# A change to a kernel

A Trainium2 kernel in raw Bass. Each change is traced through the code before it is run; then its result is given, and at the end why.

## The inputs

From the reference program:

~~~python
D_MODEL = 1024
BATCH = 1
SEQ = 1024
DEPTH = 1
CONV_WIDTH = D_MODEL // 2
RWKV_WIDTH = D_MODEL - CONV_WIDTH
RWKV_HEAD = 64
RWKV_HEADS = RWKV_WIDTH // RWKV_HEAD
CONV_K = 31
DECAY_LORA = 64
A_LORA = 64
GATE_LORA = 160
D_FF = 2816
FFN_CONV_K = 3
N_RWKV_IN = 3 * RWKV_WIDTH + DECAY_LORA + A_LORA + GATE_LORA
N_IN = 2 * CONV_WIDTH + N_RWKV_IN
RWKV_SPLITS = (RWKV_WIDTH, 2 * RWKV_WIDTH, 3 * RWKV_WIDTH,
               3 * RWKV_WIDTH + DECAY_LORA, 3 * RWKV_WIDTH + DECAY_LORA + A_LORA)
RMS_EPS = 1e-6
LN_EPS = 1e-5
LNX_EPS = 64e-5
DEPTH_2 = 2
HEAD_DIM = 64
ATTN_WIDTH = D_MODEL
N_Q_HEADS = ATTN_WIDTH // HEAD_DIM
N_KV_HEADS = N_Q_HEADS // 4
Q_PER_KV = N_Q_HEADS // N_KV_HEADS
KV_WIDTH = N_KV_HEADS * HEAD_DIM
WINDOW = 128
ATTN_BLOCK = 128
D_INNER = D_MODEL
SSM_HEAD_DIM = 64
N_SSM_HEADS = D_INNER // SSM_HEAD_DIM
N_SSM_GROUPS = 2
SSM_HEADS_PER_GROUP = N_SSM_HEADS // N_SSM_GROUPS
D_STATE = 128
CONV_WIDTH_2 = 4
CHUNK = 128
RMS_EPS_2 = 1e-5
def setup_inputs(seed=0):
    out = dict(first_inputs(seed))
    for name, value in second_inputs(seed + 1).items():
        if name != "x":
            out[name + "_2"] = value
    return out
def setup_inputs(seed=0):
    import zlib
    import numpy as np
    out = dict(_drawn_inputs(seed))
    spreads = {}
    factors = {'mix_post_g': 3.131,
     'conv_dw_b': 6.601,
     'conv_ln_g': 3.947,
     'conv_ln_b': 8.0,
     'w2': 4.409,
     'k_k': 4.347,
     'k_a': 3.777,
     'lnx_g': 5.781,
     'lnx_b': 8.0,
     'ffn_pre_g': 2.762,
     'ffn_post_g': 3.897,
     'ffn_dw_b': 6.919,
     'conv_b_2': 5.768,
     'd_skip_2': 2.752,
     'ssm_norm_w_2': 8.0,
     'sinks_2': 5.386}
    for name, (base, spread) in spreads.items():
        noise = np.random.default_rng([zlib.crc32(name.encode()), seed]).standard_normal(out[name].shape)
        drawn = base * np.exp(spread * noise) if base else spread * noise
        out[name] = __import__('jax').numpy.asarray(drawn.astype(out[name].dtype))
    for name, factor in factors.items():
        out[name] = (out[name] * factor).astype(out[name].dtype)
    return out
~~~

## The kernel

This version passes the check below. Parts that the changes do not touch are left out, as marked.

~~~python
from collections import namedtuple
from contextlib import ExitStack
import numpy as np
import concourse.bass as bass
from concourse import mybir
F32 = mybir.dt.float32
F32R = mybir.dt.float32r
ACT = mybir.ActivationFunctionType
ALU = mybir.AluOpType
AX = mybir.AxisListType.X
P = 128
T = 1024
D = 1024
TT = T // P
KT = D // P
NH = T // 2
CW = 512
CT = CW // P
CONV_K = 31
CPAD = CONV_K - 1
HD = 64
RH = CW // HD
LORA = 64
GLORA = 160
CH = 64
BLK = 16
D_FF = 2816
FT = D_FF // P
# ... lines 29 to 33 left out
DI = 1024
SH = DI // HD
# ... lines 36 to 57 left out
CONSTS = {}
# ... lines 59 to 84 left out
def alloc(m, ctx, name, shape, dtype=F32):
    m.tensors += 1
    return ctx.enter_context(m.nc.sbuf_tensor(f"{name}_sb{m.tensors}", shape, dtype))
# ... lines 88 to 90 left out
        self.ctx = ExitStack()
        self.tensors = 0
        self.phases = 0
        self.used = []
# ... lines 95 to 97 left out
    m.PS = m.ctx.enter_context(nc.psum_tensor("PS", [P, 8, 512], F32))
# ... lines 99 to 110 left out
        self.eng, self.sem, self.n = eng, sem, 0
# ... lines 112 to 115 left out
def phase(m, names):
    m.phases += 1
    handles = [m.nc.alloc_semaphore(f"{n}_{m.phases}") for n in names.split()]
    m.used += handles
    return namedtuple("Signals", names)(*handles)
def recycle(m):
    m.nc.clear_and_free_semaphores(m.used)
    m.used = []
    m.nc.all_engine_barrier()
class AdaColumns:
    signals = "w_in0 w_in1 used columns biased"
    def __init__(self, m, s, sub, slots, bank, width=512):
        self.m, self.s, self.sub, self.slots, self.bank, self.width = m, s, sub, slots, bank, width
        self.blocks = 2 * D // width
    def load(self, sp, b):
        if b >= 2:
            sp.wait_ge(self.s.used, b - 1)
        at = 3 * D * self.sub + b * self.width
        sp.dma_start(self.slots[b % 2], self.m.t.ada_w[:, at:at + self.width].rearrange("(k p) n -> p k n", p=P)
                     ).then_inc((self.s.w_in0, self.s.w_in1)[b % 2], 16)
    def products(self, pe, b):
        pe.wait_ge((self.s.w_in0, self.s.w_in1)[b % 2], 16 * (b // 2 + 1))
        for j in range(self.width // P):
            at = b * (self.width // P) + j
# ... lines 140 to 146 left out
        both = m.small[:, 32:32 + 2 * KT]
# ... lines 148 to 156 left out
class NormedIn:
# ... lines 158 to 165 left out
        self.rstd, self.eps = m.small[:, TT:2 * TT], m.small[:, 2 * TT:2 * TT + 1]
        self.sums = m.small[:, 0:TT]
    def at(self, n):
# ... lines 169 to 253 left out
def in_projection(m, MIX, RKVQ, LO, HH, HL, h):
    nc, t, PS = m.nc, m.t, m.PS
    with ExitStack() as ctx:
# ... lines 257 to 269 left out
        N = len(jobs)
# ... lines 271 to 276 left out
        pair = lambda n: n % 4
# ... lines 278 to 286 left out
        def _(sp):
            h.sync(sp)
            for n, job in enumerate(jobs):
                if n >= 2:
                    sp.wait_ge(s.split, n - 1)
                at, w = column[job[0]] + job[1] * P, width(job)
# ... lines 293 to 317 left out
        def _(act):
            h.scalar(act)
            act.wait_ge(s.om, 1)
            for n, (kind, i) in enumerate(jobs):
# ... lines 322 to 329 left out
                else:
                    r = rows((kind, i))
                    nc.scalar.activation(LO[0:r, i], bank2(m, pair(n), r), ACT.Identity,
                                         scale=om[0:r, 12 + i:13 + i]).then_inc(s.part, 1)
# ... lines 334 to 338 left out
        def _(dve):
            v = nc.vector
            h.vector(dve)
            v.tensor_scalar(om[:], m.col("mu", 0, 15), -1.0, 1.0, ALU.mult, ALU.add).then_inc(s.om, 1)
# ... lines 343 to 355 left out
            for n, (kind, i) in enumerate(jobs):
# ... lines 357 to 365 left out
                elif kind in ("rkv", "lora"):
                    at = i if kind == "rkv" else 12 + i
                    r = rows((kind, i))
                    dst = (RKVQ if kind == "rkv" else LO)[0:r, i, 1:T]
                    dve.wait_ge(s.part, shifts.index((kind, i)) + 1)
# ... lines 371 to 377 left out
def conv_branch(m, MIX, GM, room, rows):
    nc, t, PS = m.nc, m.t, m.PS
    with ExitStack() as ctx:
# ... lines 381 to 387 left out
        eps = m.small[:, 0:1]
# ... lines 389 to 398 left out
        def _(pool):
            for i, g in enumerate((t.mix_post_g, t.ffn_post_g)):
                pool.dma_start(rows[:, i, 0], t.ada_b[:, (3 * i + 2) * D:(3 * i + 3) * D].to_broadcast([P, D])
                               ).then_inc(s.rows_in, 16)
                pool.dma_start(rows[:, i, 1], g.to_broadcast([P, D])).then_inc(s.rows_in, 16)
# ... lines 404 to 425 left out
        def _(act):
# ... lines 427 to 432 left out
            act.wait_ge(s.eps, 1)
            nc.scalar.activation(rstd[:], bank2(m, 1), ACT.Sqrt, scale=1.0 / CW, bias=eps).then_inc(s.root, 1)
# ... lines 435 to 439 left out
        def _(dve):
            nc.vector.memset(eps, LN_EPS).then_inc(s.eps, 1)
# ... lines 442 to 447 left out
            dve.wait_ge(s.root, 1)
            nc.vector.reciprocal(rstd[:], rstd[:]).then_inc(s.chain, 1)
            dve.wait_ge(s.chain, 1)
            for q in range(CT):
                nc.vector.tensor_tensor(MIX[:, q], MIX[:, q], rstd[:], ALU.mult).then_inc(s.out, 1)
            dve.wait_ge(s.rows_in, 64)
            for i in range(2):
                dve.wait_ge(s.gate_used, 2 * i + 2)
                nc.vector.tensor_tensor(GM[:, i], bank2(m, 3), rows[:, i, 0], ALU.add).then_inc(s.gate_free, 1)
                dve.wait_ge(s.gate_free, i + 1)
                nc.vector.tensor_tensor(GM[:, i], GM[:, i], rows[:, i, 1], ALU.mult).then_inc(s.gain, 1)
def rwkv_operands(m, RKVQ, LO, G2, A, CS, PC, bonus):
    nc, t, PS = m.nc, m.t, m.PS
    with ExitStack() as ctx:
# ... lines 462 to 487 left out
        def _(pe):
            for q in range(CT):
                pe.wait_ge(s.sq, q + 1)
                if q >= 2:
                    pe.wait_ge(s.root, q - 1)
# ... lines 493 to 499 left out
            pe.wait_ge(s.root, CT)
# ... lines 501 to 510 left out
            for q in range(CT):
# ... lines 512 to 515 left out
                last.then_inc(s.bonus, 1)
# ... lines 517 to 519 left out
        def _(act):
            for q in range(CT + 1):
# ... lines 522 to 525 left out
                if q:
# ... lines 527 to 529 left out
                    nc.scalar.activation(nrm[:, (q - 1) % 2], bank2(m, 2 * ((q - 1) % 2)), ACT.Sqrt).then_inc(s.root, 1)
# ... lines 531 to 544 left out
        def _(dve):
# ... lines 546 to 550 left out
            for q in range(CT):
                v.tensor_scalar(Q(q), K(q), m.col("k_k", q), None, ALU.mult)
                dve.wait_ge(s.root, q + 1)
# ... lines 554 to 557 left out
            for q in range(CT):
                dve.wait_ge(s.sig, 2 * q + 2)
                if q >= 2:
                    dve.wait_ge(s.bonus, q - 1)
# ... lines 562 to 564 left out
            for q in range(CT):
                d = tmp[:, q % 2]
                if q < 2:
                    dve.wait_ge(s.bonus, q + 3)
# ... lines 569 to 579 left out
                v.tensor_tensor(K(q), K(q), ex[:, 1], ALU.mult)
                dve.wait_ge(s.e3, q + 1)
                v.tensor_copy(PC[:, q], ex[:, 2, CH - 1::CH])
                v.tensor_tensor(R(q), R(q), ex[:, 2], ALU.mult).then_inc(s.e3_used, 1)
            v.tensor_copy(bonus[:], PS[:, 7, 0:TT * RH])
            ada.finish(dve)
def rwkv_recurrence(m, RKVQ, A, PC, LO, G2, bonus):
    nc, t, PS = m.nc, m.t, m.PS
    with ExitStack() as ctx:
        tok = m.HT[:, 4:8].rearrange("p (g a) (b c) -> p g (a b) c", g=2, b=2)
        BR = alloc(m, ctx, "b_products", [P, 2, RH, 2, CH])
        GR = alloc(m, ctx, "k_products", [P, 2, RH, 2, CH])
        N2 = alloc(m, ctx, "n_parts", [P, 2, 2 * RH * CH])
        P2 = alloc(m, ctx, "power2", [P, 2, 2 * RH * CH])
# ... lines 594 to 600 stand in the diff
        ND, NE = (square_of(N2[:])[:, :, i] for i in range(2))
        ZZ, WU, XR = wide_of(N2[:]), wide_of(P2[:]), wide_of(P4[:])
        PW2, PW4 = square_of(P2[:]), square_of(P4[:])
# ... lines 604 to 650 stand in the diff
        every = [(f, par, 4 * par + f, 2 * f + par) for f in range(CT) for par in range(2)]
        half = lambda c: slice(c * CH, (c + 1) * CH)
        feat = lambda par: slice(par * HD, (par + 1) * HD)
        hcol = lambda h: slice(h * HD, (h + 1) * HD)
        @block.sync
        def _(sp):
            sp.dma_start(LNX[:, 0], t.lnx_g.to_broadcast([P, CW])).then_inc(s.rows_in, 16)
            sp.dma_start(LNX[:, 1], t.lnx_b.to_broadcast([P, CW])).then_inc(s.rows_in, 16)
# ... lines 659 to 669 stand in the diff
                        b, at = (bank, i * CH) if width == CH else (bank + par, f * width)
                        last = pe.matmul(PS[half(c), b, at:at + width], left[half(c), i], right[half(c), i],
                                         start=start and (width == CH or f == 0), stop=stop, skip_group_check=check)
                return last
            for k, g, name, eng, banks in plan:
                key = (k, g, name)
                if name == "Y":
                    continue
                for other in before[key]:
                    empty(pe, other)
                b0 = banks[0]
                cols = unit_cols(k)
                chunk = lambda c: slice(k * P + c * CH, k * P + (c + 1) * CH)
                v, nb, kn, q = (tok[:, g, i] for i in range(4))
                if name in ("TRa", "TRb"):
                    if name == "TRa" and k >= 2:
                        pe.wait_ge(s.bonus, k - 1)
# ... lines 687 to 711 left out
                elif name == "AP1":
                    empty(pe, (k, g, "SQ1a"))
                    pe.wait_ge(s.ib, k + 1)
# ... lines 715 to 751 left out
                    empty(pe, (k, g, "Z"))
                    last = by_chunk(b0, FT_[:, g], ZZ[:, g], P, False, False, True)
                elif name == "H2":
                    empty(pe, (k, g, "H1"))
                    empty(pe, (k, g, "F2"))
                    last = by_chunk(b0, FQ[:, g], ZZ[:, g], P, False, True, True)
                elif name == "MT":
                    empty(pe, (k, g, "H2"))
                    for f, par, i, h in every:
                        for c in range(2):
                            last = pe.matmul(PS[feat(par), b0 + c, f * HD:(f + 1) * HD], WU[half(c), g, i, 0:HD],
                                             nb[half(c), hcol(h)], start=True, stop=True)
                elif name == "ZT":
                    for f, par, i, h in every:
# ... lines 766 to 799 stand in the diff
                elif name == "YT":
                    pe.wait_ge(s.y_ready, k + 1)
                    for f in range(CT):
                        last = pe.transpose(PS[:, b0, f * P:(f + 1) * P], Yk(k)[:, f], m.const("ident"))
                last.then_inc(s.pe, 1)
        @block.scalar
        def _(act):
            def square(k):
                empty(act, (k, k % 2, "Y"))
                nc.scalar.activation(Y2k(k), Yk(k), ACT.Square).then_inc(s.squared, 1)
            def root(k):
                act.wait_ge(s.varied, k + 1)
                nc.scalar.activation(st[:, k % 2, 1], st[:, k % 2, 1], ACT.Sqrt, scale=1.0 / HD, bias=m.small[:, 0:1]
                                     ).then_inc(s.rooted, 1)
            both = lambda b0: PS[:, b0:b0 + 2, :].rearrange("p a c -> p (a c)")
            def turned(key, b0):
                act.wait_ge(s.pe, filled[key])
                nc.scalar.copy(MIX_Y[:, :, unit_cols(key[0])], PS[:, b0, :].rearrange("p (q c) -> p q c", q=CT)
                               ).then_inc(s.act, 1)
            for k, g, name, eng, banks in plan[:-2]:
                if eng != "act":
                    continue
                key, b0 = (k, g, name), banks[0]
# ... lines 823 to 825 left out
                act.wait_ge(s.pe, filled[key])
                B = PS[:, b0, :]
# ... lines 828 to 831 left out
                elif name == "GV":
                    act.wait_ge(s.act, emptied[(k, g, "TRb")][1])
                    for par in range(2):
                        nc.scalar.copy(XR[:, g, 4 * par:4 * par + 4, 0:HD], tok[:, g, 3].rearrange(
                            "p (f a c) -> p a f c", f=CT, a=2)[:, par])
                    ins = nc.scalar.copy(XR[:, g, :, HD:P], B.rearrange("p (h c) -> p h c", h=RH))
                elif name == "GT":
                    ins = nc.scalar.copy(GTk(k), B.rearrange("p (q c) -> p q c", q=CT))
                elif name == "Z":
                    ins = nc.scalar.copy(flat(ZZ[:, g]), both(b0))
                elif name == "H2":
                    ins = nc.scalar.copy(flat(WU[:, g]), both(b0))
                elif name == "FR":
                    ins = nc.scalar.copy(FT_[:, g], B.rearrange("p (h c) -> p h c", h=RH))
                else:
                    out = {"SQ1b": PW2[:, g, 1], "SQ2b": PW4[:, g, 1], "SQ3": P8[:, g]}[name]
                    ins = nc.scalar.copy(flat(out), B)
# ... lines 849 to 860 stand in the diff
        def _(pool):
            def gain(k):
                y, rows = Yk(k), lambda i: LNX[:, i].rearrange("p (q c) -> p q c", q=CT)
                pool.wait_ge(s.normed, k + 1)
                nc.gpsimd.tensor_tensor(y, y, rows(0), ALU.mult).then_inc(s.gained, 1)
                pool.wait_ge(s.gained, 3 * k + 1)
                nc.gpsimd.tensor_tensor(y, y, rows(1), ALU.add).then_inc(s.gained, 1)
                pool.wait_ge(s.gained, 3 * k + 2)
                pool.wait_ge(s.bonus, k + 1)
# ... lines 870 to 893 stand in the diff
            v = nc.vector
            v.memset(m.small[:, 0:1], LNX_EPS).then_inc(s.eps, 1)
            v.memset(S[:], 0.0).then_inc(s.init, 1)
            heads = lambda ap: ap.rearrange("p f (a c) -> p f a c", a=2)
            of_bank = lambda ap: ap.rearrange("p (f a c) -> p f a c", f=CT, a=2)
            stat = lambda k, i: st[:, k % 2, i].rearrange("p (f a) -> p f a", a=2)
            wide = lambda ap: ap.unsqueeze(3).to_broadcast([P, CT, 2, HD])
            def mask(name, n=1):
                at = CONSTS[name][0]
                return m.consts[:, at:at + n * CH].unsqueeze(1).to_broadcast([P, RH, n * CH])
            def y_variance(k):
                dve.wait_ge(s.squared, k + 1)
                v.tensor_reduce(stat(k, 1), heads(Y2k(k)), AX, ALU.add).then_inc(s.varied, 1)
            def y_normed(k):
                dve.wait_ge(s.rooted, k + 1)
                do(v.reciprocal(st[:, k % 2, 2], st[:, k % 2, 1]))
                v.tensor_tensor(heads(Yk(k)), heads(Yk(k)), wide(stat(k, 2)), ALU.mult).then_inc(s.normed, 1)
            def y_gated(k):
# ... lines 912 to 918 stand in the diff
                key, b0 = (k, g, name), banks[0]
                dve.wait_ge(s.pe, filled[key])
                B = PS[:, b0, :]
                both = flat(PS[:, b0:b0 + len(banks), :])
                by_head = lambda ap: ap.rearrange("p (h c) -> p h c", h=RH)
                two = PS[:, b0:b0 + len(banks), 0:CT * CH].rearrange("p a (f c) -> p a f c", f=CT)
                if name in ("PB", "PG"):
                    out, names = (BR, "incl_up") if name == "PB" else (GR, "incl_up_2")
                    ins = v.tensor_tensor(out[:, g].rearrange("p h a c -> p h (a c)"), by_head(both), mask(names, 2),
                                          ALU.mult)
                elif name == "N":
                    quads = lambda ap: ap.rearrange("p (a f) c -> p a f c", a=2)
                    v.tensor_tensor(quads(ND[:, g]), two, quads(mask("diag_low")), ALU.mult)
                    ins = v.tensor_tensor(quads(NE[:, g]), two, quads(mask("off_low")), ALU.mult)
                elif name in ("SQ1a", "SQ2a"):
                    ins = v.tensor_copy(flat((PW2 if name == "SQ1a" else PW4)[:, g, 0]), B)
                elif name in ("AP1", "AP2", "AP3"):
                    ins = v.tensor_tensor(flat(IB[:, g]), flat(IB[:, g]), B, ALU.add)
                elif name == "FF":
                    ins = v.tensor_copy(FF[:, g], by_head(B))
                elif name == "F2":
                    ins = v.tensor_copy(flat(FQ[:, g]), B)
                elif name == "H1":
                    ins = v.tensor_copy(flat(ZZ[:, g]), both)
                elif name == "MT":
                    ident = m.const("ident_heads").unsqueeze(1).unsqueeze(1).to_broadcast([P, 2, CT, HD])
                    ins = v.tensor_tensor(MT[:, g], two, ident, ALU.add)
                elif name == "ZT":
                    r = RKVQ[:, 0:CT, unit_cols(k)].rearrange("p f (a c) -> p a f c", a=2)
# ... lines 948 to 954 stand in the diff
                    do(v.tensor_scalar(st[:, g, 0], st[:, g, 0], 1.0 / HD, None, ALU.mult))
                    ins = v.tensor_tensor(heads(Yk(k)), of_bank(B), wide(stat(k, 0)), ALU.subtract)
# ... lines 957 to 965 stand in the diff
        W = alloc(m, ctx, "w_out", [P, KT, D])
        tmp = alloc(m, ctx, "scaled", [P, 2, D])
        junk = alloc(m, ctx, "junk", [P, D])
        s = phase(m, "w_in0 w_in1 x_in eps prod rooted ps_free chain done stored")
        block = ctx.enter_context(nc.Block())
        ss, rstd, eps = m.small[:, 0:TT], m.small[:, TT:2 * TT], m.small[:, 2 * TT:2 * TT + 1]
        @block.sync
        def _(sp):
            for half, sem in enumerate((s.w_in0, s.w_in1)):
                cols = slice(half * NH, (half + 1) * NH)
                sp.dma_start(W[:, :, cols], w[:, cols].rearrange("(k p) n -> p k n", p=P)).then_inc(sem, 16)
            sp.dma_start(X[:], t.x.rearrange("(k p) n -> p k n", p=P)).then_inc(s.x_in, 16)
            for k in range(TT):
                sp.wait_ge(s.done, 2 * k + 2)
# ... lines 980 to 994 left out
        def _(act):
            act.wait_ge(s.eps, 1)
            for k in range(TT):
                act.wait_ge(s.prod, k + 1)
                nc.scalar.activation(junk[:], bank2(m, k % 4), ACT.Square, accum_out=ss[:, k:k + 1]
                                     ).then_inc(s.chain, 1)
                act.wait_ge(s.chain, k + 1)
                nc.scalar.activation(rstd[:, k:k + 1], ss[:, k:k + 1], ACT.Sqrt, scale=1.0 / D, bias=eps
                                     ).then_inc(s.rooted, 1)
        @block.vector
        def _(dve):
            v = nc.vector
            v.memset(eps, RMS_EPS).then_inc(s.eps, 1)
            dve.wait_ge(s.x_in, 16)
            for k in range(TT):
                dve.wait_ge(s.rooted, k + 1)
                v.reciprocal(rstd[:, k:k + 1], rstd[:, k:k + 1]).then_inc(s.done, 1)
                dve.wait_ge(s.done, 2 * k + 1)
# ... lines 1013 to 1015 left out
                v.tensor_tensor(X[:, k], X[:, k], tmp[:, k % 2], ALU.add).then_inc(s.done, 1)
def up_projection(m, MID, HH, HL, h):
    nc, t, PS = m.nc, m.t, m.PS
    with ExitStack() as ctx:
# ... lines 1020 to 1022 left out
        Z = alloc(m, ctx, "z", [P, 2, T])
# ... lines 1024 to 1028 left out
        def _(sp):
            h.sync(sp)
            sp.sem_inc(s.raw_free, 2)
            with sp.Fori(0, FT // 2) as i:
                at = [[sp.snap(i * 2 * P + j * P + c * D_FF) for c in range(2)] for j in range(2)]
# ... lines 1034 to 1065 left out
        def _(act):
            h.scalar(act)
            with act.Fori(0, FT // 2) as i:
                for j in range(2):
# ... lines 1070 to 1077 left out
                    nc.scalar.activation(Z[:, 0], Z[:, 0], ACT.Silu).then_inc(s.silu, 1)
        @block.vector
        def _(dve):
# ... lines 1081 to 1084 left out
            with dve.Fori(0, FT // 2) as i:
                for j in range(2):
                    for c in range(2):
                        n = 2 * j + c
                        dve.wait_ge(s.tap2, i * 4 + n + 1)
                        for tap in (1, 2):
# ... lines 1091 to 1094 left out
                            if tap == 1:
                                ins.then_inc(s.chain, 1)
                                dve.wait_ge(s.chain, i * 4 + n + 1)
# ... lines 1098 to 1100 left out
                    v.tensor_tensor(MID[:, bass.ds(i * 2 + j, 1), :].rearrange("p a b -> p (a b)"), Z[:, 0],
                                    Z[:, 1], ALU.mult).then_inc(s.mid, 1)
def down_projection(m, MID, GM, src, dst):
    nc, t, PS = m.nc, m.t, m.PS
    with ExitStack() as ctx:
        F = alloc(m, ctx, "f", [P, TT, D])
        X = alloc(m, ctx, "x_tokens", [P, TT, D])
# ... lines 1108 to 1115 left out
        ss, rstd, eps = m.small[:, 0:2 * TT], m.small[:, 2 * TT:3 * TT], m.small[:, 3 * TT:3 * TT + 1]
        steps = [(half, q) for half in range(2) for q in range(FT)]
# ... lines 1118 to 1131 left out
        def _(pool):
            for i in range(len(steps)):
                pool.wait_ge(raw_in[i % 2], 16 * (i // 2 + 1))
                if i >= 2:
                    pool.wait_ge(s.used, i - 1)
# ... lines 1137 to 1140 left out
            for k in range(TT):
                pool.wait_ge(s.scaled, k + 1)
                nc.gpsimd.tensor_tensor(X[:, k], X[:, k], F[:, k], ALU.add).then_inc(s.out, 1)
        @block.tensor
        def _(pe):
            for i, (half, q) in enumerate(steps):
# ... lines 1147 to 1157 left out
                if q < FT - 1:
                    last.then_inc(s.used, 1)
                else:
                    pe.wait_ge(s.prod, TT * (half + 1))
                    pe.sem_inc(s.used, 1)
        @block.scalar
        def _(act):
            act.wait_ge(s.eps, 1)
# ... lines 1166 to 1170 left out
            for i, (half, q) in enumerate(steps):
                if i == FT:
                    move(0)
                if i >= 2:
                    act.wait_ge(s.used, i - 1)
                nc.scalar.copy(MH[:, i % 2], MID[:, q]).then_inc(s.high, 1)
            move(1)
            for k in range(TT):
# ... lines 1179 to 1183 left out
                nc.scalar.activation(rstd[:, k:k + 1], ss[:, k:k + 1], ACT.Sqrt, scale=1.0 / D, bias=eps
                                     ).then_inc(s.rooted, 1)
        @block.vector
        def _(dve):
            do = Chain(dve, s.chain)
            v = nc.vector
            v.memset(eps, RMS_EPS).then_inc(s.eps, 1)
# ... lines 1191 to 1193 left out
            for k in range(TT):
                dve.wait_ge(s.rooted, k + 1)
# ... lines 1196 to 1198 left out
class TurnedIn:
# ... lines 1200 to 1203 left out
    def at(self, n):
# ... lines 1205 to 1231 left out
class StepSizes:
# ... lines 1233 to 1238 left out
        self.sums, self.ends = m.PS[:, 0, 0:TT * SH], m.PS[:, 2, 0:TT * SH]
# ... lines 1240 to 1261 left out
    def vector(self, dve):
# ... lines 1263 to 1266 left out
        every = lambda row: row.unsqueeze(1).to_broadcast([P, TT, SH])
# ... lines 1268 to 1292 left out
def projections_and_attention(m, layer, w, sinks, HH, HL, x, step, attn_d, xbc_d, gate_d):
    nc, t, PS = m.nc, m.t, m.PS
    G4 = 4
    with ExitStack() as ctx:
# ... lines 1297 to 1316 left out
        N = len(units)
# ... lines 1318 to 1331 left out
        before = {job: sum(o[0] in ("xbc", "zs") for o in staged[:j] if slot[o] == slot[job])
# ... lines 1333 to 1340 left out
        pair = lambda n: 2 + n % 2
        @block.sync
        def _(sp):
# ... lines 1344 to 1346 left out
            for n, (kind, i) in enumerate(jobs):
                if n >= 3:
                    sp.wait_ge(s.split, n - 2)
                at = column[kind] + i * P
# ... lines 1351 to 1362 left out
        def _(pe):
# ... lines 1364 to 1376 left out
            def scores(u):
                g, nb = units[u]
# ... lines 1379 to 1384 left out
                for i in range(G4):
                    at, b = (i // 2) * 2 * P, HD * (i % 2)
# ... lines 1387 to 1391 left out
            def turn(u):
                g, nb = units[u]
                pe.wait_ge(s.probs, u + 1)
                for a in range(2):
# ... lines 1396 to 1398 left out
                    for i in range(G4):
                        at = ((i % 2) * 2 + i // 2) * P
# ... lines 1401 to 1403 left out
            def out(u):
                g, nb = units[u]
                pe.wait_ge(s.moved0, u + 1)
                pe.wait_ge(s.moved1, u + 1)
                for odd in range(2):
                    for a in range(1 if nb == 0 else 0, 2):
                        last = pe.matmul(PS[odd * HD:(odd + 1) * HD, 2 * (u % 2), 0:2 * P],
                                         V[:, nb - 1 + a, g * HD:(g + 1) * HD],
                                         PT[:, u % 2, a, odd * 2 * P:(odd + 1) * 2 * P],
                                         start=a == 0 or nb == 0, stop=a == 1)
                last.then_inc(s.outed, 1)
# ... lines 1415 to 1450 left out
        def _(pool):
# ... lines 1452 to 1460 left out
            for u in range(N):
                g, nb = units[u]
# ... lines 1463 to 1469 left out
        def _(act):
# ... lines 1471 to 1518 left out
            def exps(u):
                g, nb = units[u]
# ... lines 1521 to 1564 left out
        def _(dve):
            do = Chain(dve, s.chain)
            v = nc.vector
            def bias(u):
                g, nb = units[u]
# ... lines 1570 to 1574 left out
                for i in range(G4):
                    h, at = G4 * g + i, (i // 2) * 2 * P
# ... lines 1577 to 1606 left out
            def gate(u):
                g, nb = units[u]
# ... lines 1609 to 1628 left out
def state_space(m, d_skip, xbc_d, gate_d, DT, DA, NA, EI, DE, CD):
    nc, t, PS, HT = m.nc, m.t, m.PS, m.HT
    BF16 = mybir.dt.bfloat16
    GW = DI // SG
    with ExitStack() as ctx:
# ... lines 1634 to 1641 left out
        Y = alloc(m, ctx, "y", [P, 2, DI])
        tmp = alloc(m, ctx, "y_tmp", [P, DI])
        BC = alloc(m, ctx, "b_and_cb", [P, 512])
        S = alloc(m, ctx, "state", [P, DI])
        DS = alloc(m, ctx, "skip_rows", [P, SH])
        eps = m.small[:, 0:1]
# ... lines 1648 to 1651 left out
        order = [("B", "act", 7, 1), ("R0", "act", 4, 1), ("X", "act", 0, 2), ("R1", "act", 5, 1),
                 ("R2", "act", 4, 1), ("R3", "act", 5, 1), ("G", "dve", 0, 2),
                 ("YO", "dve", 2, 2), ("ST", "dve", 6, 2), ("SS", "act", 4, 1), ("YD", "dve", 0, 2)]
        plan = [(c - (name in ("G", "SS")), name, eng, bank, n) for c in range(TT) for name, eng, bank, n in order
                if name not in ("G", "SS") or c]
        plan += [(TT - 1, "G", "dve", 0, 2), (TT - 1, "SS", "act", 4, 1)]
        count, filled, emptied, before, last_in = {"act": 0, "dve": 0}, {}, {}, {}, {}
        for i, (c, name, eng, bank, n) in enumerate(plan):
# ... lines 1660 to 1664 left out
        def empty(eng, key):
            who, n = emptied[key]
            eng.wait_ge(s.act if who == "act" else s.dve, n)
# ... lines 1668 to 1676 left out
        def _(pe):
            pe.wait_ge(s.masks, 3)
            pe.wait_ge(s.x_in0, 16)
            for c, name, eng, bank, n in plan:
# ... lines 1681 to 1684 left out
                B = PS[:, bank, :]
# ... lines 1686 to 1696 left out
                elif name[0] == "R":
                    r = int(name[1])
                    pe.matmul(B, identb[:], negb[:].rearrange("p a b -> p (a b)"), start=True, stop=False,
                              skip_group_check=True)
                    for i in range(4):
                        at = c * SH + 4 * r + i
# ... lines 1703 to 1734 left out
        def _(act):
# ... lines 1736 to 1740 left out
            for c, name, eng, bank, n in plan:
# ... lines 1742 to 1746 left out
                B = PS[:, bank, :]
# ... lines 1748 to 1781 left out
        def _(dve):
            v = nc.vector
            do = Chain(dve, s.chain)
            v.tensor_copy(identb[:], m.const("ident")).then_inc(s.masks, 1)
# ... lines 1786 to 1802 left out
            for c in range(TT):
# ... lines 1804 to 1810 left out
                pair = lambda b: PS[:, b:b + 2, :].rearrange("p a (h c) -> p (a h) c", c=HD)
# ... lines 1812 to 1828 left out
def mix_and_norm(m, layer, w, ln_g, ln_b, attn_d, src, dst):
    nc, t, PS, HT = m.nc, m.t, m.PS, m.HT
    Q = 2 * KT
    with ExitStack() as ctx:
# ... lines 1833 to 1843 left out
        sums, mean, rstd, eps, squares = (m.small[:, i * TT:(i + 1) * TT] for i in range(5))
        eps = eps[:, 0:1]
        X = HT
        tiles = list(range(KT, Q)) + list(range(KT))
# ... lines 1848 to 1965 left out
def first_block(m, x_mid, dst):
    nc, t = m.nc, m.t
    with ExitStack() as whole:
        GM = alloc(m, whole, "gates", [P, 2, D])
        with ExitStack() as mixing:
            MIX = alloc(m, mixing, "mix", [P, CT, T])
            RKVQ = alloc(m, mixing, "rkvq", [P, 4 * CT, T])
# ... lines 1973 to 1981 left out
            with ExitStack() as inner:
                G2 = alloc(m, inner, "g2", [P, 2, CW])
                PC = alloc(m, inner, "chunk_decay", [P, CT, T // CH])
                bonus = alloc(m, inner, "bonus", [P, TT * RH])
# ... lines 1986 to 1995 left out
def second_layer(m, i, src, dst):
    t = m.t
    row = lambda ap: ap[i:i + 1]
    scratch = lambda name, tiles: m.nc.dram_tensor(f"{name}_{i}", (tiles, P, T), F32, kind="Internal").ap()
    attn_d, xbc_d, gate_d = scratch("attn", KT), scratch("xbc", XT), scratch("gate", KT)
    with ExitStack() as whole:
        DT, DA, NA, EI, DE, CD = (alloc(m, whole, n, [P, TT * SH]) for n in ("dt", "dta", "na", "ei", "de", "cd"))
        with ExitStack() as ctx:
            HH, HL = (alloc(m, ctx, n, [P, KT, T], F32R) for n in ("x_high", "x_low"))
            x = TurnedIn(m, src if i == 0 else None, HH, HL)
            step = StepSizes(m, ctx, row(t.dt_bias_2), row(t.a_log_2), DT, NA, EI, DE, CD, DA)
# ... lines 2007 to 2069 left out
~~~

## The check

Each version is built for the chip and then run in the instruction-level simulator with its race detector on. The run must end, and the outputs must be finite and agree with the reference within bounds. A version can fail by a data race, a semaphore race, a deadlock, NaN or inf, wrong values, a read of memory that it has not written, or a refusal by the build. The simulator fills memory that was never written with NaN and refuses most reads of bytes that still belong to an earlier tile. The race detector takes semaphore waits and drains, with what follows from them, as order. Queue order serves between TensorE's matmuls and transposes, except in the row-tile case below; on another engine it does not order a compute instruction's write after an earlier compute instruction's read, whatever the distance. It also counts as data races, when nothing orders them, two engines on one PSUM bank and 32-partition quadrant, reads included; two matmuls from different row tiles of one tiling mode into one bank and quadrant; and two Pool instructions in which different Q7 cores both read or both write the same 16 partitions, the cores being counted from each operand's start partition. A wait on an engine's compute instruction covers its earlier compute instructions. Most reads of SBUF or PSUM bytes last written under another tensor's name are refused, padding included.

## Change 1, to the kernel above

~~~diff
--- before.py
+++ after.py
@@ -594,7 +594,7 @@
         P4 = alloc(m, ctx, "power4", [P, 2, 2 * RH * CH])
         IB = alloc(m, ctx, "block_inverse", [P, 2, RH, CH])
         MT = alloc(m, ctx, "transition", [P, 2, 2, CT, HD])
-        S = alloc(m, ctx, "state", [P, CT, HD])
+        S = alloc(m, ctx, "state", [P, 3, CT, HD])
         st = alloc(m, ctx, "stats", [P, 2, 4, RH])
         square_of = lambda ap: ap.rearrange("p g (a h c) -> p g a h c", a=2, h=RH)
         wide_of = lambda ap: ap.rearrange("p g (h c) -> p g h c", h=RH)
@@ -604,47 +604,58 @@
         P8, FQ = PW2[:, :, 0], PW2[:, :, 1]
         FT_, FF = GR[:, :, :, 1], BR[:, :, :, 1]
         LNX = LO[:, 0].rearrange("p (a c) -> p a c", a=2)
-        s = phase(m, "rows_in pe order act dve bonus ib normed gained eps chain init squared varied rooted y_ready")
+        s = phase(m, "rows_in pe act dve bonus ib normed gained eps chain init squared varied rooted y_ready")
         block = ctx.enter_context(nc.Block())
+        state = lambda k, c: S[:, (2 * k + c) % 3]
         unit_cols = lambda k: slice(k * P, (k + 1) * P)
         Yk = lambda k: RKVQ[:, CT:2 * CT, unit_cols(k)]
         Y2k = lambda k: RKVQ[:, 0:CT, unit_cols(k)]
         GTk = lambda k: RKVQ[:, 3 * CT:4 * CT, unit_cols(k)]
         VBk = lambda k: A[:, 0:CT, unit_cols(k)]
         MIX_Y = RKVQ[:, 2 * CT:3 * CT]
-        inner = [("TRa", (0, 1), "act"), ("TRb", (2, 3), "act"), ("PB", (0, 1), "dve"), ("N", (2, 3), "dve"),
-                 ("PG", (0, 1), "dve"), ("SQ1a", (2,), "dve"), ("SQ1b", (3,), "act"), ("AP1", (0,), "dve"),
-                 ("SQ2a", (2,), "dve"), ("SQ2b", (3,), "act"), ("AP2", (0,), "dve"),
-                 ("SQ3", (3,), "act"), ("GV", (1,), "act"), ("AP3", (0,), "dve"), ("FR", (2,), "act"), ("FF", (3,), "dve"),
-                 ("Z", (0, 1), "act"), ("F2", (2,), "dve"), ("H1", (0, 1), "dve"), ("YT", (3,), "act"),
-                 ("H2", (0, 1), "act"), ("MT", (2, 3), "dve"), ("ZT", (0, 1), "dve")]
+        steps = [("PB", 2, "dve", 1.2), ("N", 2, "dve", 0.6), ("TRa", 2, "act", 1.8), ("SQ1a", 1, "dve", 1.0),
+                 ("SQ1b", 1, "act", 1.0), ("TRb", 2, "act", 1.8), ("AP1", 1, "dve", 1.0), ("SQ2a", 1, "dve", 1.0),
+                 ("SQ2b", 1, "act", 1.0), ("PG", 2, "dve", 1.2), ("AP2", 1, "dve", 1.0), ("SQ3", 1, "act", 1.0),
+                 ("GV", 1, "act", 1.0), ("AP3", 1, "dve", 1.0), ("FR", 1, "act", 1.0),
+                 ("FF", 1, "dve", 1.0), ("Z", 2, "act", 1.2), ("F2", 1, "dve", 1.0), ("H1", 0, "dve", 1.2),
+                 ("H2", 0, "act", 1.2), ("MT", 2, "dve", 1.0), ("ZT", 2, "dve", 1.0), ("YT", 1, "act", 0.9),
+                 ("SA", 3, None, 3.0), ("S0", 0, "dve", 1.0), ("GT", 1, "act", 2.2), ("S1", 0, "dve", 1.0), ("YX", 0, None, 0.6),
+                 ("Y", 0, "dve", 0.0)]
+        whole = sum(cost for *_, cost in steps)
         plan = []
-        for pair in range(TT // 2):
-            for name, banks, eng in inner:
-                for g in range(2):
-                    k = 2 * pair + g
-                    if name != "YT":
-                        plan.append((k, g, name, eng, tuple(4 * g + b for b in banks)))
-                    elif pair:
-                        plan.append((k - 2, g, name, eng, tuple(4 * g + b for b in banks)))
-            for g in range(2):
-                k = 2 * pair + g
-                plan += [(k, g, "S0", "dve", (0, 4 * g + 2)), (k, g, "GT", "act", (4 * g + 1,)),
-                         (k, g, "S1", "dve", (0, 4 * g + 2))]
-            plan += [(2 * pair + g, g, "Y", "dve", (4 * g + 2,)) for g in range(2)]
-        plan += [(TT - 2 + g, g, "YT", "act", (4 * g + 3,)) for g in range(2)]
+        for k in range(TT + 2):
+            at, g, used = k * whole / 2, k % 2, {b: -1 for b in range(4)}
+            banks_of = {}
+            for i, (name, n, eng, cost) in enumerate(steps):
+                if n == 2:
+                    own = min(((0, 1), (2, 3)), key=lambda pair: max(used[b] for b in pair))
+                elif n == 1:
+                    own = (3,) if name == "GT" else (min((b for b in range(4) if name != "F2" or b not in banks_of["Z"]),
+                                                         key=lambda b: used[b]),)
+                else:
+                    own = {"SA": (0, 1, 2), "S0": (0,), "S1": (1,), "YX": (2,), "Y": (2,)}.get(name) or banks_of["Z"]
+                for b in own:
+                    used[b] = i
+                banks_of[name] = own
+                who = k - 2 if name == "YT" else k
+                if 0 <= who < TT and (k < TT or name == "YT"):
+                    plan.append((at, (who, g, name, eng, tuple(4 * g + b for b in own))))
+                at += cost
+        plan = [step for _, step in sorted(plan, key=lambda step: round(step[0], 3))]
         count, filled, emptied, before, last_in, done = {"act": 0, "dve": 0}, {}, {}, {}, {}, 0
         for k, g, name, eng, banks in plan:
-            count[eng] += 1
             key = (k, g, name)
-            if name == "Y":
-                filled[key] = filled[k, g, "S1"]
-            else:
+            if eng is not None:
+                count[eng] += 1
+                emptied[key] = (eng, count[eng])
+            if name != "Y":
                 done += 1
-                filled[key] = done
-            emptied[key], before[key] = (eng, count[eng]), sorted({last_in[b] for b in banks if b in last_in})
-            for b in banks:
-                last_in[b] = key
+            filled[key] = done if name != "Y" else filled[k, g, "YX"]
+            joins = name in ("H1", "H2", "S0", "S1", "YX", "Y")
+            before[key] = [] if joins else sorted({last_in[b] for b in banks if b in last_in})
+            if eng is not None:
+                for b in banks:
+                    last_in[b] = key
         def empty(eng, key):
             who, n = emptied[key]
             eng.wait_ge(s.act if who == "act" else s.dve, n)
@@ -659,11 +670,6 @@
         @block.tensor
         def _(pe):
             pe.wait_ge(s.init, 1)
-            fences = [0]
-            def fence(ins):
-                fences[0] += 1
-                ins.then_inc(s.order, 1)
-                pe.wait_ge(s.order, fences[0])
             def by_chunk(bank, left, right, width=CH, start=True, stop=True, check=False):
                 for f, par, i, h in every:
                     for c in range(2):
@@ -766,34 +772,46 @@
                         for c in range(2):
                             last = pe.matmul(PS[feat(par), b0 + c, f * CH:(f + 1) * CH], WU[half(c), g, i, 0:HD],
                                              BR[half(c), g, i, 0], start=True, stop=True)
+                elif name == "SA":
+                    empty(pe, (k, g, "MT"))
+                    empty(pe, (k, g, "ZT"))
+                    for f, par, i, h in every:
+                        for c in range(2):
+                            pe.matmul(PS[feat(par), b0 + c, f * HD:(f + 1) * HD], kn[half(c), hcol(h)],
+                                      v[half(c), hcol(h)], start=f == 0, stop=False, skip_group_check=True)
+                    for f, par, i, h in every:
+                        for c in range(2):
+                            pe.matmul(PS[feat(par), b0 + c, f * HD:(f + 1) * HD], nb[half(c), hcol(h)],
+                                      WU[half(c), g, i, HD:P], start=False, stop=False, skip_group_check=True)
+                    for f, par, i, h in every:
+                        for c in range(2):
+                            pe.matmul(PS[half(c), b0 + 2, hcol(h)], GR[half(c), g, i, 0], v[half(c), hcol(h)],
+                                      start=h == 0, stop=False, skip_group_check=True)
+                    for f, par, i, h in every:
+                        for c in range(2):
+                            last = pe.matmul(PS[half(c), b0 + 2, hcol(h)], BR[half(c), g, i, 0], WU[half(c), g, i, HD:P],
+                                             start=False, stop=False, skip_group_check=True)
                 elif name in ("S0", "S1"):
-                    c, yb = int(name[1]), banks[1]
-                    if c == 0:
-                        empty(pe, (k, g, "MT"))
-                        empty(pe, (k, g, "ZT"))
-                    out = lambda f, par: PS[feat(par), 0, f * HD:(f + 1) * HD]
+                    c = int(name[1])
+                    if c:
+                        empty(pe, (k, g, "S0"))
+                    else:
+                        pe.wait_ge(s.pe, filled[k, g, "SA"])
+                        if k:
+                            empty(pe, (k - 1, 1 - g, "S1"))
                     for f, par, i, h in every:
-                        pe.matmul(out(f, par), kn[half(c), hcol(h)], v[half(c), hcol(h)], start=f == 0, stop=False,
-                                  skip_group_check=True)
-                        last = pe.matmul(out(f, par), nb[half(c), hcol(h)], WU[half(c), g, i, HD:P], start=False,
-                                         stop=False, skip_group_check=True)
-                    if c == 0:
-                        for f, par, i, h in every:
-                            for cc in range(2):
-                                pe.matmul(PS[half(cc), yb, hcol(h)], GR[half(cc), g, i, 0], v[half(cc), hcol(h)],
-                                          start=h == 0, stop=False, skip_group_check=True)
-                            for cc in range(2):
-                                last = pe.matmul(PS[half(cc), yb, hcol(h)], BR[half(cc), g, i, 0],
-                                                 WU[half(cc), g, i, HD:P], start=False, stop=False,
-                                                 skip_group_check=True)
-                    for par in range(2):
-                        fence(last)
-                        for f in range(CT):
-                            h = 2 * f + par
-                            pe.matmul(out(f, par), MT[feat(par), g, c, f], S[feat(par), f], start=False, stop=True,
-                                      skip_group_check=True)
-                            last = pe.matmul(PS[half(c), yb, hcol(h)], RKVQ[feat(par), f, chunk(c)], S[feat(par), f],
-                                             start=False, stop=True, skip_group_check=True)
+                        pe.matmul(PS[feat(par), b0, f * HD:(f + 1) * HD], MT[feat(par), g, c, f], state(k, c)[feat(par), f],
+                                  start=False, stop=True, skip_group_check=True)
+                    for f in range(CT):
+                        last = pe.matmul(PS[half(c), 4 * g + 2, hcol(2 * f + c)], RKVQ[feat(c), f, chunk(c)],
+                                         state(k, c)[feat(c), f], start=False, stop=True, skip_group_check=True)
+                elif name == "YX":
+                    pe.wait_ge(s.pe, filled[k, g, "S1"])
+                    for f in range(CT):
+                        for c in range(2):
+                            last = pe.matmul(PS[half(c), b0, hcol(2 * f + 1 - c)], RKVQ[feat(1 - c), f, chunk(c)],
+                                             state(k, c)[feat(1 - c), f], start=False, stop=True,
+                                             skip_group_check=True)
                 elif name == "GT":
                     pe.matmul(PS[:, b0, :], LO[:, 1, cols], G2[:, 0], start=True, stop=False)
                     last = pe.matmul(PS[:, b0, :], LO[0:GLORA - P, 2, cols], G2[0:GLORA - P, 1], start=False, stop=True)
@@ -849,12 +867,14 @@
                 ins.then_inc(s.act, 1)
                 if name == "TRb" and k >= 2:
                     square(k - 2)
-                if name == "SQ1b" and k >= 2:
+                if name == "SQ2b" and k >= 2:
                     root(k - 2)
-            for k in (TT - 2, TT - 1):
-                square(k)
-            for k in (TT - 2, TT - 1):
-                root(k)
+                if name == "Z" and k == TT - 1:
+                    square(TT - 2)
+                if name == "H2" and k == TT - 1:
+                    root(TT - 2)
+            square(TT - 1)
+            root(TT - 1)
             for k, g, name, eng, banks in plan[-2:]:
                 turned((k, g, name), banks[0])
         @block.gpsimd
@@ -870,24 +890,20 @@
                 nc.gpsimd.tensor_tensor(y, y, VBk(k), ALU.add).then_inc(s.gained, 1)
             pool.wait_ge(s.rows_in, 32)
             ident = m.const("ident_heads").unsqueeze(1).to_broadcast([P, RH, CH])
-            for pair in range(TT // 2):
-                for g in range(2):
-                    empty(pool, (2 * pair + g, g, "PB"))
-                    nc.gpsimd.tensor_tensor(IB[:, g], BR[:, g, :, 1], ident, ALU.add).then_inc(s.ib, 1)
-                for g in range(2):
-                    k = 2 * pair + g
-                    empty(pool, (k, g, "TRa"))
-                    pool.wait_ge(s.pe, filled[k, g, "N"])
-                    nc.gpsimd.tensor_tensor(
-                        VBk(k).rearrange("p f (a c) -> p f a c", a=2),
-                        tok[:, g, 0].rearrange("p (f a c) -> p f a c", f=CT, a=2),
-                        bonus[:, k * RH:(k + 1) * RH].rearrange("p (f a) -> p f a", a=2).unsqueeze(3).to_broadcast(
-                            [P, CT, 2, HD]), ALU.mult).then_inc(s.bonus, 1)
-                if pair:
-                    for g in range(2):
-                        gain(2 * pair - 2 + g)
-            for g in range(2):
-                gain(TT - 2 + g)
+            for k in range(TT):
+                g = k % 2
+                empty(pool, (k, g, "PB"))
+                nc.gpsimd.tensor_tensor(IB[:, g], BR[:, g, :, 1], ident, ALU.add).then_inc(s.ib, 1)
+                empty(pool, (k, g, "TRa"))
+                nc.gpsimd.tensor_tensor(
+                    VBk(k).rearrange("p f (a c) -> p f a c", a=2),
+                    tok[:, g, 0].rearrange("p (f a c) -> p f a c", f=CT, a=2),
+                    bonus[:, k * RH:(k + 1) * RH].rearrange("p (f a) -> p f a", a=2).unsqueeze(3).to_broadcast(
+                        [P, CT, 2, HD]), ALU.mult).then_inc(s.bonus, 1)
+                if k >= 2:
+                    gain(k - 2)
+            for k in (TT - 2, TT - 1):
+                gain(k)
         @block.vector
         def _(dve):
             do = Chain(dve, s.chain)
@@ -912,7 +928,8 @@
                 dve.wait_ge(s.gained, 3 * k + 3)
                 empty(dve, (k, k % 2, "GT"))
                 v.tensor_tensor(Yk(k), Yk(k), GTk(k), ALU.mult).then_inc(s.y_ready, 1)
-            after = {"N": y_variance, "SQ1a": y_normed, "AP3": y_gated}
+            after = {"AP1": y_variance, "AP2": y_normed, "F2": y_gated}
+            late = {"H1": y_variance, "MT": y_normed, "S1": y_gated}
             for k, g, name, eng, banks in plan:
                 if eng != "dve":
                     continue
@@ -948,7 +965,7 @@
                     ins = v.tensor_tensor(r, two, r, ALU.add)
                 elif name in ("S0", "S1"):
                     c = int(name[1])
-                    ins = v.tensor_tensor(S[:], B[:, 0:CT * HD].rearrange("p (f i) -> p f i", f=CT),
+                    ins = v.tensor_tensor(state(k, c + 1), B[:, 0:CT * HD].rearrange("p (f i) -> p f i", f=CT),
                                           PC[:, :, 2 * k + c].unsqueeze(2).to_broadcast([P, CT, HD]), ALU.mult)
                 elif name == "Y":
                     do(v.tensor_reduce(stat(k, 0), of_bank(B), AX, ALU.add))
@@ -957,9 +974,10 @@
                 ins.then_inc(s.dve, 1)
                 if k >= 2 and name in after:
                     after[name](k - 2)
+                if k == TT - 1 and name in late:
+                    late[name](TT - 2)
             for part in (y_variance, y_normed, y_gated):
-                for k in (TT - 2, TT - 1):
-                    part(k)
+                part(TT - 1)
 def out_projection(m, tiles, w, GM, X, dst):
     nc, t, PS = m.nc, m.t, m.PS
     with ExitStack() as ctx:
~~~

### Trace

1. Hunks in diff order.
   - `S` becomes `[P, 3, CT, HD]`, which adds 2048 bytes per partition.
   - Semaphore `order` is dropped. `state` rotates three slots, and `plan` is rebuilt from timed `steps`, with banks picked per unit. `emptied`, `filled` and `before` are rebuilt.
   - `fence` is removed.
   - The PE code gets `SA`, a new `S0`/`S1`, and `YX`.
   - Act `square`/`root` move to `SQ2b`, `Z` and `H2`.
   - Pool runs per unit, and its wait on `filled[k, g, "N"]` is gone.
   - DVE `after`/`late` change, the state write goes to `state(k, c + 1)`, and the tail handles only `TT - 1`.

2. Offsets. Summing costs gives PB 0, N 1.2, TRa 1.8, SQ1a 3.6, SQ1b 4.6, TRb 5.6, AP1 7.4, SQ2a 8.4, SQ2b 9.4, PG 10.4, AP2 11.6, SQ3 12.6, GV 13.6, AP3 14.6, FR 15.6, FF 16.6, Z 17.6, F2 18.8, H1 19.8, H2 21.0, MT 22.2, ZT 23.2, YT 24.2, SA 25.1, S0 28.1, GT 29.1, S1 31.3, YX 32.3, Y 32.9. The total is 32.9, so units start 16.45 apart. Y(k) ties with PB(k+2). The sort is stable on values rounded to three digits and Y(k) was appended first, so units of one parity never interleave, except YT(k-2).
   Are `plan[-2:]` still the two last YTs? YT(6) lies at 40.65 after the start of unit 7, and YT(7) at 57.1, both past 32.9. They are.

3. Banks within a group, by hand: PB 01, N 23, TRa 01, SQ1a 2, SQ1b 3, TRb 01, AP1 2, SQ2a 3, SQ2b 0, PG 23, AP2 1, SQ3 0, GV 2, AP3 3, FR 1, FF 0, Z 23, F2 1, H1 and H2 23, MT 01, ZT 23, YT 0, SA 012, S0 0, GT 3, S1 1, YX and Y 2.
   Could anything overwrite Z's banks before H2 accumulates there? Only F2 (bank 1) lies between in that group. H1 is a join with an empty `before`, but its branch has `empty(pe, (k, g, "Z"))`, and H2 waits for H1 and F2.

4. Bank handover. SA takes 0, 1, 2, whose `last_in` are YT(k-2) (MT for k < 2), MT and ZT; it also waits on MT and ZT explicitly. GT takes bank 3 after ZT. SA and YX have `eng` None and leave `last_in` alone. Then S0, S1 and Y set banks 0, 1 and 2, and GT sets 3. PB(k+2) waits S0 and S1; N(k+2) waits Y and GT. No engine reads a bank that PE is writing.

5. Counts. Each entry but Y does one `last.then_inc(s.pe, 1)` and adds one to `done`, SA and YX included. Y reuses `filled[k, g, "YX"]`, set just before. Act and DVE count only their own entries, in plan order. `s.order` goes with its only printed users.

6. Row tiles in SA. The Trainium skill's PSUM page says different row tiles must not write one bank at once. State products contract over `half(c)` and go to bank `b0 + c`, so one row tile per bank. Y products go from `half(c)` to partitions `half(c)` of `b0 + 2`, so one row tile per quadrant pair.
   S0 then writes bank 0 from row tile `par`, which differs from SA's tile for par = 1. `pe.wait_ge(s.pe, filled[k, g, "SA"])` separates them. S1 in bank 1 differs for par = 0; `empty(pe, (k, g, "S0"))` implies SA complete. Its Y product uses `feat(c)` into `half(c)`, SA's own tile. YX uses `feat(1 - c)` into `half(c)` and waits `filled[k, g, "S1"]`. The fences are replaced in full.

7. Accumulate bits. `start=f == 0` clears one bank × `feat(par)` once per (par, c), before other columns there; these then overwrite, and the second products add. Y has `start=h == 0` per `half(c)`, first in `every`. S0, S1 and YX all add with `start=False`. Heads covered: 2f+c in S0/S1, and 2f+1-c in YX, so every head of both halves once.

8. State slots. Unit 0 reads slots 0 and 1 and writes 1 and 2. Unit 1 reads 2 and 0 and writes 0 and 1. YX(0) reads slots 0 and 1 late; slot 0 is overwritten by DVE S0(1), which waits on PE's S0(1), at 44.55 against YX(0) at 32.3. The same skill page says matmuls complete in program order, so YX(0) has read. At k = 7, slots 14 % 3 = 2 and 0 are read. S0(k) waits `empty(pe, (k - 1, 1 - g, "S1"))`, and slot 0 is first filled by the memset under `s.init`.

9. The removed pool wait. `VBk(k)` overwrites `A[:, 0:CT]` of unit k, which PB and N may read. PE now runs PB, N, TRa, and `empty(pool, (k, g, "TRa"))` needs PE's TRa, so N is finished.
   TRb now comes after TRa: does it read A? Its operands are left out. The printed lines fit TRa filling `tok` 0 and TRb filling `tok` 3 (GV waits TRb for `tok[:, g, 3]`). Where `tok` 1 is turned is not printed, so a small doubt stays. PG's operands are unprinted too, but the old wait on N never covered PG.

10. Reuse of `tok`, `BR`, `GR`, `P2`, `IB` by unit k+2. Every writer follows a PE fill after SA(k), and the PE reads of unit k end there. TRa(k+2) also waits `s.bonus` at k+1, covering pool's read of unit k. Act's own read of `tok` 3 in GV(k) precedes H2(k), which MT(k) on PE needs, so TRb(k+2) is ordered. `IB` of k+2 waits `empty` PB(k+2). Inside a unit TRa, TRb and PG moved; FR still follows GV and PG before overwriting `GR[..., 1]`.

11. Deadlock on a middle trip, k = 4. Square(2) follows TRb(4), after Y(2). Variance(2) follows AP1(4). Root(2) follows SQ2b(4), later than AP1. Normed(2) follows AP2(4). Pool does IB(4), VB(4), gain(2), then IB(5), needed by AP1(5) at 23.85; AP2(4) at 11.6 comes first. Gated(2) follows F2(4), and YT(2) comes at 24.2. All point forward.

12. Tail. At k = 7 unit 5 uses the `after` hooks. Square(6) after Z (17.6) needs Y(6) (16.45). Variance(6) after H1, root(6) after H2, normed(6) after MT, gated(6) after S1 needs gained 21 from pool's gain(6). Unit 7 follows: square, variance, root, normed, gain, gated, YT(7). Counts reach 8 in order.
    `st` parity reuse: unit 5's `stat 2` is read before gated(5), which waits pool, so normed(7) writes safely.

13. R and K rows. DVE's ZT updates R before S0 (SA waits ZT). Square overwrites R(k) only after Y, hence after YX. Y writes K rows and GT writes Q rows after PB, N, TRb and PG on PE.

14. Weighing. No fault is found. The riskiest access is YX's read of `state(k, 0)` and write into bank 2 from the other row tile; `pe.wait_ge(s.pe, filled[k, g, "S1"])` and the third slot close it. What remains open is TRb's unprinted operands and whether 2 KiB fits, whose total cannot be formed. The forecast is a pass.

Verdict before the run: it passes the check (chance of passing: 84 in 100).

### Result

The version passed the check.

## Why change 1 passed

A near version failed with a data race:

~~~text
PsumBankConflict: PSUM bank conflict (core 0): PE WRITE(PS) and the earlier PE WRITE(PS) both use PSUM bank 0, partitions 64-95, and nothing orders them: the earlier instruction is PE instruction #2007 and engine PE is only synchronized with PE instructions through #1976. PSUM collision: two Tensor Engine matmuls from different row tiles (stationary operands at SBUF partitions 0 and 64, tiling mode 64x64) write the same PSUM bank quadrant (partitions 64-127 and 64-127) without ordering. The PE array runs different row tiles of one tiling mode concurrently; on trn2 this is NRT error 1004 (PSUM_COLLISION) at 4 or more fp32 columns per matmul and silently wrong sums at 1-2 columns.
[cut]
~~~

From that version to this one:

~~~diff
--- before.py
+++ after.py
@@ -796,6 +796,8 @@
                     if c:
                         empty(pe, (k, g, "S0"))
-                    elif k:
-                        empty(pe, (k - 1, 1 - g, "S1"))
+                    else:
+                        pe.wait_ge(s.pe, filled[k, g, "SA"])
+                        if k:
+                            empty(pe, (k - 1, 1 - g, "S1"))
                     for f, par, i, h in every:
                         pe.matmul(PS[feat(par), b0, f * HD:(f + 1) * HD], MT[feat(par), g, c, f], state(k, c)[feat(par), f],
~~~

The easiest place to break was the handover from `SA` to `S0`. `SA` writes bank `b0` with stationary operands at `half(0)`, into both `feat(0)` and `feat(1)`. `S0` then adds in that bank with `MT[feat(par), g, c, f]`, so for `par` 1 its row tile starts at partition 64, on output partitions 64-127 that `SA` filled from row tile 0.

The deciding rule, given by the PSUM page and the message, is that different row tiles of one tiling mode may not write one bank and quadrant unordered; PE queue order does not serve there. The line that orders them is `pe.wait_ge(s.pe, filled[k, g, "SA"])`.

The near version waited only on `empty(pe, (k - 1, 1 - g, "S1"))`, and for unit 0 on nothing. That step stands before `SA` of unit k in the plan, so it covers none of it. Its message fits: bank 0, stationary operands at 0 and 64, both on partitions 64-127. The message does not name the steps, but the two versions differ only in the wait of `S0` on `SA`, and `SA` already waits on `MT`, the earlier writer of that bank, so the pair is `SA` against `S0`.

`S1` is covered by `empty(pe, (k, g, "S0"))` and `YX` by its wait on `S1`. Before the change, `fence(last)` ahead of each `par` did this work.

On a chip. No chip run of this version is shown, and a pass in the simulator leaves that open.

The trace in hindsight. The forecast was right. Step 6 decided it: it found that `S0` switches row tile for `par` 1 and quoted the wait whose absence broke the near version. Step 14 put `YX` ahead of it as the riskiest access, yet `S0` is the one the near run shows. The offsets, banks, state slots and counts recompute as written.



Step 9 rested on unprinted `TRb` and `PG` operands, and step 13 on those of `PB`, `N`, `TRb` and `PG`. The pass settles, for this check, the doubts about `TRb` reading `A` and about the 2048 added bytes per partition.

To carry over. When a change removes fences between matmuls and splits an accumulation into steps, list the stationary start partition and tiling mode of every matmul that writes each bank and quadrant, and demand a completed wait or an explicit drain between different row tiles of one tiling mode. A wait on a previous unit's step covers only what was issued before that step.
